# A change to a kernel

A Trainium2 kernel in Tile for eight cores. Each change is traced through the code before it is run; then its result is given, and at the end why.

## The inputs

From the reference program:

~~~python
D_MODEL = 1024
BATCH = 1
SEQ = 1024
DEPTH = 1
HEAD_DIM = 64
MIX_WIDTH = D_MODEL
A_HEADS = (MIX_WIDTH // 2) // HEAD_DIM
A_KV_HEADS = 2
A_GROUP = A_HEADS // A_KV_HEADS
B_HEADS = (MIX_WIDTH // 2) // HEAD_DIM
WINDOW = 128
BLOCK = 128
D_FF = 4 * D_MODEL
EPS = 1e-6
A_Q_W = A_HEADS * HEAD_DIM
A_KV_W = A_KV_HEADS * HEAD_DIM
B_W = B_HEADS * HEAD_DIM
IN_SPLITS = tuple(np.cumsum([A_Q_W, A_KV_W, A_KV_W, B_W, B_W, B_W]).tolist())
IN_WIDTH = A_Q_W + 2 * A_KV_W + 3 * B_W + B_HEADS
kernel_name = "hybrid_swa_sinks_fox_sqrelu"
_drawn_inputs = setup_float32
def setup_float32(seed: int = 0) -> dict:
    key = jax.random.key(0)
    ks = jax.random.split(key, 14)
    f32 = jnp.float32
    x = jax.random.normal(ks[0], (BATCH, SEQ, D_MODEL), f32)
    attn_norm_g = 1.0 + 0.02 * jax.random.normal(ks[1], (D_MODEL,), f32)
    w_in = jax.random.normal(ks[2], (D_MODEL, IN_WIDTH), f32) * D_MODEL ** -0.5
    b_forget = 2.0 + 0.5 * jax.random.normal(ks[3], (B_HEADS,), f32)
    q_norm_a = 1.0 + 0.02 * jax.random.normal(ks[4], (HEAD_DIM,), f32)
    k_norm_a = 1.0 + 0.02 * jax.random.normal(ks[5], (HEAD_DIM,), f32)
    sink_logits = 0.5 * jax.random.normal(ks[6], (A_HEADS,), f32)
    q_norm_b = 1.0 + 0.02 * jax.random.normal(ks[7], (HEAD_DIM,), f32)
    k_norm_b = 1.0 + 0.02 * jax.random.normal(ks[8], (HEAD_DIM,), f32)
    w_out = jax.random.normal(ks[9], (MIX_WIDTH, D_MODEL), f32) * MIX_WIDTH ** -0.5
    mlp_norm_g = 1.0 + 0.02 * jax.random.normal(ks[10], (D_MODEL,), f32)
    w_up = jax.random.normal(ks[11], (D_MODEL, D_FF), f32) * D_MODEL ** -0.5
    w_down = jax.random.normal(ks[12], (D_FF, D_MODEL), f32) * D_FF ** -0.5
    return {"x": x, "attn_norm_g": attn_norm_g, "w_in": w_in, "b_forget": b_forget,
            "q_norm_a": q_norm_a, "k_norm_a": k_norm_a, "sink_logits": sink_logits,
            "q_norm_b": q_norm_b, "k_norm_b": k_norm_b, "w_out": w_out,
            "mlp_norm_g": mlp_norm_g, "w_up": w_up, "w_down": w_down}
def setup_float32(seed=0):
    import zlib
    import numpy as np
    out = dict(_drawn_inputs(seed))
    spreads = {}
    factors = {'attn_norm_g': 4.898,
     'q_norm_a': 8.0,
     'k_norm_a': 8.0,
     'q_norm_b': 8.0,
     'k_norm_b': 8.0,
     'mlp_norm_g': 8.97,
     'sink_logits': 8.0}
    for name, (base, spread) in spreads.items():
        noise = np.random.default_rng([zlib.crc32(name.encode()), seed]).standard_normal(out[name].shape)
        drawn = base * np.exp(spread * noise) if base else spread * noise
        out[name] = __import__('jax').numpy.asarray(drawn.astype(out[name].dtype))
    for name, factor in factors.items():
        out[name] = (out[name] * factor).astype(out[name].dtype)
    return out
def setup_inputs():
    return {k: jnp.asarray(v).astype(jnp.bfloat16) for k, v in setup_float32(0).items()}
~~~

## The kernel

This version passes the check below. Lines that stand in the diff are not repeated here, as marked.

~~~python
# ... lines 1 to 7 stand in the diff
ALU = mybir.AluOpType
ACT = mybir.ActivationFunctionType
AX = mybir.AxisListType
P = 128
NB = 8
GROUPS = [list(range(8))]
NEG = -1.0e30
EPS = 1e-6
# ... lines 16 to 21 stand in the diff
    ident = np.eye(P, dtype=np.float32)
    causal = np.where(k <= q, 0.0, NEG).astype(np.float32)
    tri = (q <= k).astype(np.float32)
    ones = np.ones((P, P), np.float32)
    cst = np.concatenate([ident, causal, causal.T, tri, ones], 1)
    ab = np.zeros((8, P, 4 * P), np.float32)
    for h in range(8):
        s = 2.0 ** -(h + 1)
# ... lines 30 to 36 stand in the diff
    pid_g = nc.gpsimd.partition_id()
    cst_np, ab_np = tables()
    cst_d = nc.inline_tensor(cst_np, name="cst_tab")
    ab_d = nc.inline_tensor(ab_np, name="ab_tab")
    x = ins["x"][0]
    w_in = ins["w_in"].rearrange("(c p) e -> p c e", p=P)
    w_out = ins["w_out"]
    w_up = ins["w_up"].rearrange("(c p) e -> p c e", p=P)
    w_down = ins["w_down"].rearrange("(c p) e -> p c e", p=P)
    out = outs[0][0]
    nc.scalar.preload_act_table_set("natural_log_exp_and_others")
    from contextlib import ExitStack
    with ExitStack() as st:
        cp = st.enter_context(tc.sbuf_pool(name="const", bufs=1))
# ... lines 51 to 84 stand in the diff
                out=sb[:, o : o + 1],
                in_=ins[n][bass.ds(pid_g, 1)].rearrange("(o f) -> o f", o=1).broadcast_to([P, 1]),
            )
# ... lines 88 to 97 stand in the diff
                nc.sync.dma_start(
                    out=wo[64 * z : 64 * z + 64, 2 * j : 2 * j + 2, :],
                    in_=w_out[z * 512 + j * 128 : z * 512 + (j + 1) * 128, :].rearrange("(r p) e -> p r e", p=64),
                )
        wu = [wp.tile([P, 8, 512], BF, name=f"wu{j}", tag=f"wu{j}") for j in range(8)]
        for j in range(8):
            for c in range(0, 8, 2):
                nc.sync.dma_start(
                    out=wu[j][:, c : c + 2, :], in_=w_up[:, c : c + 2, j * 512 : (j + 1) * 512]
                )
# ... lines 108 to 141 stand in the diff
        nc.gpsimd.tensor_copy(g2f[:], g2[:])
        gqf = cp.tile([64, 2], F32, name="gqf")
# ... lines 144 to 162 stand in the diff
        nc.gpsimd.memset(spsum[:], 0.0)
        recv = [cp.tile([64, 8, P], BF, name=f"recv{h}") for h in range(2)]
        S = {}
# ... lines 166 to 183 stand in the diff
            nc.scalar.activation(out=r[:], in_=pj[:, 400:401], func=ACT.Ln, scale=1.0 / 1024, bias=epsb[:])
            nc.scalar.activation(out=r[:], in_=r[:], func=ACT.Exp, scale=-0.5)
            v = sp.tile([P, 1], F32, name="v")
            nc.vector.tensor_scalar(
                out=v[:], in0=pj[:, 400:401], scalar1=64 * EPS / 1024, scalar2=64 * EPS * EPS,
                op0=ALU.mult, op1=ALU.add,
            )
            sq = sp.tile([P, 256], F32, name="sq")
            nc.scalar.activation(out=sq[:], in_=pj[:, 0:256], func=ACT.Square)
            rs = sp.tile([P, 4], F32, name="rs")
            nc.vector.tensor_reduce(
                out=rs[:], in_=sq[:].rearrange("p (g d) -> p g d", g=4), axis=AX.X, op=ALU.add
            )
            nc.scalar.activation(out=rs[:], in_=rs[:], func=ACT.Ln, bias=v[:])
            nc.scalar.activation(out=rs[:], in_=rs[:], func=ACT.Exp, scale=-0.5)
            ts = tsrc[i % 2]
            nc.vector.tensor_tensor(
                out=ts[:, :, 0:64],
                in0=pj[:, 0:256].rearrange("p (g d) -> p g d", g=4),
                in1=rs[:].unsqueeze(2).broadcast_to([P, 4, 64]),
                op=ALU.mult,
            )
            z = sp.tile([P, 1], F32, name="z")
            nc.vector.tensor_scalar(
                out=z[:], in0=pj[:, 384:385], scalar1=r[:], scalar2=sbf[:, 1:2], op0=ALU.mult, op1=ALU.add
            )
            nc.scalar.activation(
                out=vab[:, i, :, 0:64], in_=pj[:, 256:384].rearrange("p (g d) -> p g d", g=2),
                func=ACT.Copy, scale=r[:],
            )
            a = sp.tile([P, 1], F32, name="a")
            nc.scalar.activation(out=a[:], in_=z[:], func=ACT.Abs)
            nc.scalar.activation(out=a[:], in_=a[:], func=ACT.Exp, scale=-1.0)
            nc.scalar.activation(out=a[:], in_=a[:], func=ACT.Ln, bias=1.0)
            spl = sp.tile([P, 1], F32, name="spl")
            nc.vector.scalar_tensor_tensor(
                out=spl[:], in0=z[:], scalar=0.0, in1=a[:], op0=ALU.min, op1=ALU.subtract
            )
            hl = sp.tile([P, 4], FP, name="hl")
            nc.vector.tensor_copy(hl[:, 0:1], spl[:])
            nc.vector.tensor_tensor(out=hl[:, 1:2], in0=spl[:], in1=hl[:, 0:1], op=ALU.subtract)
            if i > 0:
                nc.gpsimd.tensor_copy(hl[:, 2:3], spsum[:])
                nc.gpsimd.tensor_tensor(out=hl[:, 3:4], in0=spsum[:], in1=hl[:, 2:3], op=ALU.subtract)
            nc.gpsimd.tensor_tensor(out=spsum[:], in0=spsum[:], in1=spl[:], op=ALU.add)
            S[i]["hl"] = hl
        def C(i):
            hl = S[i]["hl"]
            cps = ps.tile([P, 512], F32, name="cps", tag="misc", bufs=2)
            c1 = cps[:, 0:1]
            nc.tensor.matmul(c1, tri, hl[:, 0:1], start=True, stop=False)
            nc.tensor.matmul(c1, tri, hl[:, 1:2], start=False, stop=(i == 0))
            if i > 0:
                nc.tensor.matmul(c1, ones, hl[:, 2:3], start=False, stop=False)
# ... lines 238 to 247 stand in the diff
            ts = tsrc[i % 2]
# ... lines 249 to 257 stand in the diff
            lo = 0 if i > 0 else 1
            blks = [("A", s) for s in range(lo, 2)] + [("B", j) for j in range(i + 1)]
            return [blks[a : a + 4] for a in range(0, len(blks), 4)], lo
        def S1(i):
            t0 = slice(i * P, (i + 1) * P)
            chs, lo = chunks(i)
            mx = sp.tile([P, 4], F32, name="mx")
            mb = []
            for ci, ch in enumerate(chs):
                s = ps.tile([P, 512], F32, name="s", tag="s", bufs=4)
                nA = sum(1 for t, _ in ch if t == "A")
# ... lines 269 to 275 stand in the diff
                if bl:
                    b0, b1 = bl[0], bl[-1]
                    has_d = b1 == i
                    nc.tensor.matmul(
                        s[:, nA * P : (nA + len(bl)) * P], qT[0:67, 0, t0], kT[0:67, 0, b0 * P : (b1 + 1) * P],
                        start=True, stop=not has_d,
                    )
# ... lines 283 to 289 stand in the diff
                if bl:
                    nc.vector.reduce_max(mx[:, ci : ci + 1], s[:, nA * P : (nA + len(bl)) * P], axis=AX.X)
                    mb.append(ci)
            mg = maug[i % 2]
            nc.vector.tensor_scalar(
                out=mg[:, 1, 64:65], in0=mx[:, 3:4], scalar1=sbf[:, 0:1], scalar2=-1.0 / 64, op0=ALU.max, op1=ALU.mult
            )
            if len(mb) > 1:
                nc.vector.reduce_max(mx[:, mb[0] : mb[0] + 1], mx[:, mb[0] : mb[-1] + 1], axis=AX.X)
            nc.vector.tensor_scalar(
                out=mg[:, 0, 64:65], in0=mx[:, mb[0] : mb[0] + 1], scalar1=-1.0 / 64, scalar2=None, op0=ALU.mult
            )
            nc.scalar.activation(
                out=es[i % 2][:, 0:1], in_=mg[:, 1, 64:65], func=ACT.Exp, scale=64.0, bias=sbf[:, 0:1]
            )
        def M(i):
            t0 = slice(i * P, (i + 1) * P)
            mg = maug[i % 2]
            tm = ps.tile([P, 2, P], FP, name="tm", tag="misc", bufs=2)
            for s in range(2):
                nc.tensor.transpose(tm[:, s, :], mg[:, s, :], idf[:])
            nc.vector.tensor_copy(qT[64:65, :, t0], tm[64:65, :, :])
        def S2(i):
            t0 = slice(i * P, (i + 1) * P)
            chs, lo = chunks(i)
            S[i]["p"] = {}
            for ci, ch in enumerate(chs):
                s = ps.tile([P, 4, P], F32, name="s2", tag="s", bufs=4)
                for b, (t, j) in enumerate(ch):
# ... lines 319 to 325 stand in the diff
                        )
                    else:
                        nc.tensor.matmul(
# ... lines 329 to 335 stand in the diff
                    S[i]["p"][tj] = p[:, b, :]
        def PV(i):
            lo = 0 if i > 0 else 1
            pt = S[i]["p"]
# ... lines 340 to 348 stand in the diff
            mix = sp.tile([P, 2, 64], BF, name="mix")
            nc.vector.tensor_tensor(
                out=mix[:], in0=acc[:, :, 0:64], in1=den[:].unsqueeze(2).broadcast_to([P, 2, 64]), op=ALU.mult
            )
            del S[i]
            return mix
        R = {}
        def OPT(h):
# ... lines 357 to 368 stand in the diff
                )
                for r in range(8):
                    nc.tensor.matmul(
                        po[:, c, :], wo[:, r, c * P : (c + 1) * P], mT[:, r, :], start=False, stop=(r == 7)
                    )
            hs = slice(h * 64, h * 64 + 64)
            hT = R["hT"]
            nc.vector.tensor_tensor(
                out=hT[:, h, :, :], in0=po[:], in1=g2f[:].unsqueeze(2).broadcast_to([P, 8, 64]), op=ALU.mult
            )
            nc.scalar.copy(R["x1T"][:, :, hs], po[:])
            nc.scalar.activation(out=R["sqT"][:, :, hs], in_=po[:], func=ACT.Square)
        def U(h, j, tag):
            pu = ps.tile([P, 4, 64], F32, name="pu", tag=tag)
            for f in range(4):
                for c in range(8):
                    nc.tensor.matmul(
# ... lines 386 to 492 stand in the diff
~~~

## The check

Each version is built for the chip and then run in the instruction-level simulator with its race detector on. The run must end, and the outputs must be finite and agree with the reference within bounds. A version can fail by a data race, a semaphore race, a deadlock, NaN or inf, wrong values, a read of memory that it has not written, or a refusal by the build. The simulator fills memory that was never written with NaN and refuses most reads of bytes that still belong to an earlier tile. Tile gives a tile its slot at its first write; tiles of one tag take their slots in the order in which the code first writes them, while other ready work may be reordered; a deadlock over slots is found when the kernel is built.

## Change 1, to the kernel above

~~~diff
--- before.py
+++ after.py
@@ -1,7 +1,10 @@
+import ml_dtypes
 import numpy as np
 import concourse.bass as bass
 import concourse.tile as tile
 from concourse import mybir
+from concourse.kernels.custom_comms.operand import get_peer_info
+from concourse.libnrt import PhysicalAddress, logical_to_physical_core_id
 F32 = mybir.dt.float32
 BF = mybir.dt.bfloat16
 FP = mybir.dt.float16
@@ -16,6 +19,9 @@
 PE = mybir.EngineType.PE
 def input_shard_spec():
     return {}
+def core_on_chip(arm, r):
+    lg = arm.logical - arm.logical % 8 + r
+    return PhysicalAddress.from_phys(logical_to_physical_core_id(lg, arm.node_id_4), node_id=arm.node_id_4)
 def tables():
     q = np.arange(P)[:, None]
     k = np.arange(P)[None, :]
@@ -30,7 +36,7 @@
         diag = np.where(k <= q, -s * (q - k), NEG)
         prev = np.where(k > q, -s * (q + P - k), NEG)
         ab[h] = np.concatenate([prev, diag, prev.T, diag.T], 1)
-    return cst, ab.astype(np.float32)
+    return cst.astype(ml_dtypes.bfloat16), ab.astype(ml_dtypes.bfloat16)
 def kernel(tc, ins, outs):
     nc = tc.nc
     pid_s = nc.sync.partition_id()
@@ -51,34 +57,39 @@
         wp = st.enter_context(tc.sbuf_pool(name="wts", bufs=1))
         sp = st.enter_context(tc.sbuf_pool(name="work", bufs=2))
         ps = st.enter_context(tc.psum_pool(name="ps", bufs=1))
-        p1x = ExitStack()
-        p1 = p1x.enter_context(tc.sbuf_pool(name="ph1", bufs=1))
-        xlo = p1.tile([P, 4, 1024], BF, name="xlo")
+        xlo = wp.tile([P, 4, 1024], BF, name="xlo", tag="xlo")
         xhi = wp.tile([P, 4, 1024], BF, name="xhi", tag="wd1_2")
         xb = [(xlo if i < 4 else xhi)[:, i % 4, :] for i in range(NB)]
+        cst = cp.tile([P, 5 * P], BF, name="cst")
+        wraw = wp.tile([P, 8, 512], BF, name="wraw", tag="wd1_3")
+        g1 = cp.tile([P, 8], BF, name="g1")
         nc.sync.dma_start(out=xb[0], in_=x[0:P, :])
-        cst = p1.tile([P, 5 * P], F32, name="cst")
-        nc.scalar.dma_start(out=cst[:], in_=cst_d[:, :])
-        wraw = wp.tile([P, 8, 512], BF, name="wraw", tag="wd1_3")
-        for off, src in (
-            (0, 1280 + pid_s * 64),
-            (64, 512 + (pid_s // 4) * 64),
-            (128, 768 + pid_s * 64),
-            (192, pid_s * 64),
-            (256, 640 + (pid_s // 4) * 64),
-            (320, 1792 + pid_s * 64),
-        ):
-            nc.sync.dma_start(out=wraw[:, :, off : off + 64], in_=w_in[:, :, bass.ds(src, 64)])
-        nc.sync.dma_start(out=wraw[:, :, 384:385], in_=w_in[:, :, bass.ds(2304 + pid_s, 1)])
-        g1 = cp.tile([P, 8], BF, name="g1")
         nc.scalar.dma_start(out=g1[:], in_=ins["attn_norm_g"].rearrange("(c p) -> p c", p=P))
+        nc.sync.dma_start(out=cst[:, 0:P], in_=cst_d[:, 0:P])
+        w_b = ins["w_in"][:, 768:2304].rearrange("(c p) (g h e) -> p c g h e", p=P, g=3, h=8)
+        w_kva = ins["w_in"][:, 512:768].rearrange("(c p) (g h e) -> p c g h e", p=P, g=2, h=2)
+        wslot = wraw[:, :, 0:384].rearrange("p c (g u e) -> p c g u e", g=3, u=2)
+        for c0 in (0, 4):
+            cs = slice(c0, c0 + 4)
+            for g in range(3):
+                nc.sync.dma_start(
+                    out=wslot[:, cs, g, 0, :], in_=w_in[:, cs, bass.ds(768 + 512 * g + pid_s * 64, 64)]
+                )
+            for g in range(2):
+                nc.sync.dma_start(
+                    out=wslot[:, cs, 1 + g, 1, :], in_=w_in[:, cs, bass.ds(512 + 128 * g + (pid_s // 4) * 64, 64)]
+                )
+            nc.sync.dma_start(out=wslot[:, cs, 0, 1, :], in_=w_in[:, cs, bass.ds(pid_s * 64, 64)])
+            if c0 == 0:
+                nc.sync.dma_start(out=wraw[:, :, 384:385], in_=w_in[:, :, bass.ds(2304 + pid_s, 1)])
         for i in range(1, NB):
             nc.sync.dma_start(out=xb[i], in_=x[i * P : (i + 1) * P, :])
         gq = cp.tile([64, 4], BF, name="gq")
         for o, n in enumerate(("q_norm_b", "q_norm_a", "k_norm_b", "k_norm_a")):
             nc.scalar.dma_start(out=gq[:, o : o + 1], in_=ins[n].rearrange("(p o) -> p o", o=1))
-        ab32 = p1.tile([P, 4 * P], F32, name="ab32")
-        nc.gpsimd.dma_start(out=ab32[:], in_=ab_d[bass.ds(pid_g, 1), :, :].rearrange("o p f -> (o p) f"))
+        nc.gpsimd.dma_start(out=cst[:, P:], in_=cst_d[:, P:])
+        abm = cp.tile([P, 4 * P], BF, name="abm")
+        nc.gpsimd.dma_start(out=abm[:], in_=ab_d[bass.ds(pid_g, 1), :, :].rearrange("o p f -> (o p) f"))
         sb = cp.tile([P, 2], BF, name="sb")
         for o, n in enumerate(("sink_logits", "b_forget")):
             nc.gpsimd.dma_start(
@@ -88,10 +99,10 @@
         g2 = cp.tile([P, 8], BF, name="g2")
         nc.scalar.dma_start(out=g2[:], in_=ins["mlp_norm_g"].rearrange("(c p) -> p c", p=P))
         xown = cp.tile([P, 1024], BF, name="xown")
-        for i in range(NB):
-            nc.gpsimd.dma_start(
-                out=xown[16 * i : 16 * i + 16, :], in_=x[bass.ds(i * P + pid_g * 16, 16), :]
-            )
+        nc.sync.dma_start(
+            out=xown[:],
+            in_=x.rearrange("(i r a) d -> r i a d", i=8, r=8)[bass.ds(pid_s, 1)].rearrange("o i a d -> (o i) a d"),
+        )
         wo = wp.tile([P, 8, 1024], BF, name="wo")
         for j in range(4):
             for z in range(2):
@@ -108,34 +119,42 @@
         wd = [[wp.tile([P, 8, 512], BF, name=f"wd{h}_{j}", tag=f"wd{h}_{j}") for j in range(4)] for h in range(2)]
         for h in range(2):
             for j in range(4):
-                for c in range(0, 8, 4):
+                for c in range(0, 8, 2):
                     nc.sync.dma_start(
-                        out=wd[h][j][:, c : c + 4, :],
-                        in_=w_down[:, j * 8 + c : j * 8 + c + 4, h * 512 : (h + 1) * 512],
+                        out=wd[h][j][:, c : c + 2, :],
+                        in_=w_down[:, j * 8 + c : j * 8 + c + 2, h * 512 : (h + 1) * 512],
                     )
         epsb = cp.tile([P, 1], F32, name="epsb")
         nc.vector.memset(epsb[:], EPS)
-        idb = cp.tile([P, P], BF, name="idb")
-        nc.vector.tensor_copy(idb[:], cst[:, 0:P])
+        onesb = cp.tile([P, 1], BF, name="onesb")
+        nc.vector.memset(onesb[:], 1.0)
+        kT = cp.tile([P, 2, 1024], FP, name="kT")
+        qT = cp.tile([P, 2, 1024], FP, name="qT")
+        nc.vector.memset(qT[64:67, 0, :], 64.0)
+        nc.vector.memset(qT[64:67, 1, :], 0.0)
+        nc.vector.memset(qT[64:65, 0, :], 0.0)
+        vab = cp.tile([P, NB, 2, 65], BF, name="vab")
+        nc.vector.memset(vab[:, :, :, 64:65], 1.0)
+        idb = cst[:, 0:P]
         idf = cp.tile([P, P], FP, name="idf")
-        nc.vector.tensor_copy(idf[:], cst[:, 0:P])
+        nc.vector.tensor_copy(idf[:], idb)
         g1f = cp.tile([P, 8], F32, name="g1f")
         nc.vector.tensor_copy(g1f[:], g1[:])
-        win = p1.tile([P, 8, 385], FP, name="win")
+        win = cp.tile([P, 8, 385], FP, name="win")
         for c in range(8):
-            nc.vector.tensor_scalar(
-                out=win[:, c, :], in0=wraw[:, c, 0:385], scalar1=g1f[:, c : c + 1], scalar2=None, op0=ALU.mult
-            )
-        cmask = cp.tile([P, 2 * P], BF, name="cmask")
-        nc.gpsimd.tensor_copy(cmask[:], cst[:, P : 3 * P])
+            if c % 2 == 0:
+                nc.vector.tensor_scalar(
+                    out=win[:, c, :], in0=wraw[:, c, 0:385], scalar1=g1f[:, c : c + 1], scalar2=None, op0=ALU.mult
+                )
+            else:
+                nc.scalar.activation(
+                    out=win[:, c, :], in_=wraw[:, c, 0:385], func=ACT.Copy, scale=g1f[:, c : c + 1]
+                )
+        cmask = cst[:, P : 3 * P]
         tro = cp.tile([P, 2 * P], FP, name="tro")
         nc.gpsimd.tensor_copy(tro[:], cst[:, 3 * P : 5 * P])
         tri = tro[:, 0:P]
         ones = tro[:, P : 2 * P]
-        onesb = cp.tile([P, 1], BF, name="onesb")
-        nc.gpsimd.memset(onesb[:], 1.0)
-        abm = cp.tile([P, 4 * P], BF, name="abm")
-        nc.gpsimd.tensor_copy(abm[:], ab32[:])
         sbf = cp.tile([P, 2], F32, name="sbf")
         nc.gpsimd.tensor_copy(sbf[:], sb[:])
         g2f = cp.tile([P, 8], F32, name="g2f")
@@ -144,19 +163,12 @@
         nc.vector.scalar_tensor_tensor(
             out=gqf[:], in0=gq[:, 0:2], scalar=8.0, in1=gq[:, 2:4], op0=ALU.mult, op1=ALU.mult
         )
-        kT = cp.tile([P, 2, 1024], FP, name="kT")
-        qT = cp.tile([P, 2, 1024], FP, name="qT")
-        nc.gpsimd.memset(qT[64:67, 0, :], 64.0)
-        nc.gpsimd.memset(qT[64:67, 1, :], 0.0)
-        nc.gpsimd.memset(qT[64:65, 0, :], 0.0)
-        vab = cp.tile([P, NB, 2, 65], BF, name="vab")
-        nc.gpsimd.memset(vab[:, :, :, 64:65], 1.0)
         tsrc = [cp.tile([P, 4, P], FP, name=f"tsrc{i}") for i in range(2)]
         maug = [cp.tile([P, 2, P], FP, name=f"maug{i}") for i in range(2)]
         es = [cp.tile([P, 2], F32, name=f"es{i}") for i in range(2)]
         for i in range(2):
             nc.gpsimd.memset(tsrc[i][:], 0.0)
-            nc.gpsimd.memset(tsrc[i][:, 0:2, 64:65], 64.0)
+            nc.gpsimd.memset(tsrc[i][:, 2:4, 64:65], 64.0)
             nc.gpsimd.memset(maug[i][:], 0.0)
             nc.gpsimd.memset(es[i][:], 0.0)
         spsum = cp.tile([P, 1], F32, name="spsum")
@@ -166,18 +178,22 @@
         def T(i):
             tp = ps.tile([P, 8, P], BF, name="tp", tag="tp")
             for c in range(8):
-                nc.tensor.transpose(tp[:, c, :], xb[i][:, c * P : (c + 1) * P], idb[:])
+                nc.tensor.transpose(tp[:, c, :], xb[i][:, c * P : (c + 1) * P], idb)
             xT = sp.tile([P, 8, P], BF, name="xT")
             nc.vector.tensor_copy(xT[:, 0:4, :], tp[:, 0:4, :])
             nc.scalar.copy(xT[:, 4:8, :], tp[:, 4:8, :])
             sqx = sp.tile([P, 8, P], BF, name="sqx")
             nc.gpsimd.tensor_tensor(out=sqx[:], in0=xT[:], in1=xT[:], op=ALU.mult)
             S[i] = dict(xT=xT, sqx=sqx)
-        def J(i):
-            xT, sqx = S[i]["xT"], S[i]["sqx"]
+        def J1(i):
             pj = ps.tile([P, 512], F32, name="pj", tag="pj")
-            for c in range(8):
-                nc.tensor.matmul(pj[:, 0:385], xT[:, c, :], win[:, c, :], start=(c == 0), stop=(c == 7))
+            S[i]["pj"] = pj
+            for c in range(6):
+                nc.tensor.matmul(pj[:, 0:385], S[i]["xT"][:, c, :], win[:, c, :], start=(c == 0), stop=False)
+        def J2(i):
+            xT, sqx, pj = S[i]["xT"], S[i]["sqx"], S[i]["pj"]
+            for c in range(6, 8):
+                nc.tensor.matmul(pj[:, 0:385], xT[:, c, :], win[:, c, :], start=False, stop=(c == 7))
             for c in range(8):
                 nc.tensor.matmul(pj[:, 400:401], sqx[:, c, :], onesb[:], start=(c == 0), stop=(c == 7))
             r = sp.tile([P, 1], F32, name="r")
@@ -238,10 +254,10 @@
                 nc.tensor.matmul(c1, ones, hl[:, 3:4], start=False, stop=True)
             ts = tsrc[i % 2]
             nc.vector.tensor_scalar(
-                out=ts[:, 0, 65:66], in0=c1, scalar1=-1.0 / 64, scalar2=None, op0=ALU.mult
+                out=ts[:, 2, 65:66], in0=c1, scalar1=-1.0 / 64, scalar2=None, op0=ALU.mult
             )
             nc.vector.scalar_tensor_tensor(
-                out=ts[:, 0, 66:67], in0=c1, scalar=-1.0 / 64, in1=ts[:, 0, 65:66], op0=ALU.mult, op1=ALU.subtract
+                out=ts[:, 2, 66:67], in0=c1, scalar=-1.0 / 64, in1=ts[:, 2, 65:66], op0=ALU.mult, op1=ALU.subtract
             )
         def Q(i):
             t0 = slice(i * P, (i + 1) * P)
@@ -249,9 +265,9 @@
             tq = ps.tile([P, 4, P], FP, name="tq", tag="misc", bufs=2)
             for s in range(4):
                 nc.tensor.transpose(tq[:, s, :], ts[:, s, :], idf[:])
-            nc.scalar.copy(kT[0:67, :, t0], tq[0:67, 0:2, :])
+            nc.scalar.copy(kT[0:67, :, t0], tq[0:67, 2:4, :])
             nc.vector.tensor_tensor(
-                out=qT[0:64, :, t0], in0=tq[0:64, 2:4, :], in1=gqf[:].unsqueeze(2).broadcast_to([64, 2, P]),
+                out=qT[0:64, :, t0], in0=tq[0:64, 0:2, :], in1=gqf[:].unsqueeze(2).broadcast_to([64, 2, P]),
                 op=ALU.mult,
             )
         def chunks(i):
@@ -269,7 +285,7 @@
                 bl = [j for t, j in ch if t == "B"]
                 if nA:
                     a0 = (i - 1 + lo) * P
-                    nc.tensor.matmul(s[:, 0 : nA * P], idb[:], abm[:, lo * P : 2 * P], start=True, stop=False)
+                    nc.tensor.matmul(s[:, 0 : nA * P], idb, abm[:, lo * P : 2 * P], start=True, stop=False)
                     nc.tensor.matmul(
                         s[:, 0 : nA * P], qT[0:67, 1, t0], kT[0:67, 1, a0 : (i + 1) * P], start=False, stop=True
                     )
@@ -283,7 +299,7 @@
                     if has_d:
                         e = nA + len(bl)
                         nc.tensor.matmul(
-                            s[:, (e - 1) * P : e * P], idb[:], cmask[:, 0:P], start=False, stop=True
+                            s[:, (e - 1) * P : e * P], idb, cmask[:, 0:P], start=False, stop=True
                         )
                 if nA:
                     nc.vector.reduce_max(mx[:, 3:4], s[:, 0 : nA * P], axis=AX.X)
@@ -319,7 +335,7 @@
                     if t == "A":
                         kb = i - 1 + j
                         nc.tensor.matmul(
-                            s[:, b, :], idb[:], abm[:, (2 + j) * P : (3 + j) * P], start=True, stop=False
+                            s[:, b, :], idb, abm[:, (2 + j) * P : (3 + j) * P], start=True, stop=False
                         )
                         nc.tensor.matmul(
                             s[:, b, :], kT[0:67, 1, kb * P : (kb + 1) * P], qT[0:67, 1, t0], start=False, stop=True
@@ -329,7 +345,7 @@
                             s[:, b, :], kT[0:67, 0, j * P : (j + 1) * P], qT[0:67, 0, t0], start=True, stop=(j < i)
                         )
                         if j == i:
-                            nc.tensor.matmul(s[:, b, :], idb[:], cmask[:, P : 2 * P], start=False, stop=True)
+                            nc.tensor.matmul(s[:, b, :], idb, cmask[:, P : 2 * P], start=False, stop=True)
                 p = sp.tile([P, 4, P], BF, name="p", bufs=6)
                 nc.scalar.activation(out=p[:, 0 : len(ch), :], in_=s[:, 0 : len(ch), :], func=ACT.Exp)
                 for b, tj in enumerate(ch):
@@ -340,9 +356,9 @@
             accf = ps.tile([P, 512], F32, name="acc", tag="misc", bufs=2)
             acc = accf[:, 0:130].rearrange("p (g d) -> p g d", g=2)
             for s in range(lo, 2):
-                nc.tensor.matmul(acc[:, 0, :], pt["A", s], vab[:, i - 1 + s, 0, :], start=(s == lo), stop=(s == 1))
+                nc.tensor.matmul(acc[:, 0, :], pt["A", s], vab[:, i - 1 + s, 1, :], start=(s == lo), stop=(s == 1))
             for j in range(i + 1):
-                nc.tensor.matmul(acc[:, 1, :], pt["B", j], vab[:, j, 1, :], start=(j == 0), stop=(j == i))
+                nc.tensor.matmul(acc[:, 1, :], pt["B", j], vab[:, j, 0, :], start=(j == 0), stop=(j == i))
             den = sp.tile([P, 2], F32, name="den")
             nc.vector.tensor_tensor(out=den[:], in0=acc[:, :, 64], in1=es[i % 2][:], op=ALU.add)
             nc.vector.reciprocal(den[:], den[:])
@@ -357,12 +373,12 @@
             rT = ps.tile([P, 8, 64], BF, name="rT", tag="tp")
             for r in range(8):
                 nc.tensor.transpose(rT[:, r, :], recv[h][:, r, :], idb[0:64, 0:64])
-            mT = R["p2"].tile([P, 8, 64], BF, name=f"mT{h}")
+            mT = sp.tile([P, 8, 64], BF, name=f"mT{h}", tag="mT")
             nc.vector.tensor_copy(mT[:], rT[:])
             R["mT", h] = mT
         def OP(h):
             mT = R["mT", h]
-            po = ps.tile([P, 8, 64], F32, name="po", tag="pj")
+            po = ps.tile([P, 8, 64], F32, name="po", tag="tp")
             for c in range(8):
                 nc.tensor.matmul(
                     po[:, c, :], xown[:, c * P : (c + 1) * P], idb[:, h * 64 : h * 64 + 64], start=True, stop=False
@@ -386,107 +402,127 @@
                         pu[:, f, :], wu[j][:, c, f * P : (f + 1) * P], R["hT"][:, h, c, :],
                         start=(c == 0), stop=(c == 7),
                     )
-            rl = R["p2"].tile([P, 4, 64], F32, name="rl", tag="rl", bufs=2)
+            rl = sp.tile([P, 4, 64], F32, name="rl", tag="rl", bufs=2)
             nc.scalar.activation(out=rl[:], in_=pu[:], func=ACT.Relu)
             nc.vector.scalar_tensor_tensor(
-                out=R["hid"][j][:, :, h * 64 : h * 64 + 64], in0=pu[:], scalar=0.0, in1=rl[:],
+                out=R["hid"][:, j, :, h * 64 : h * 64 + 64], in0=pu[:], scalar=0.0, in1=rl[:],
                 op0=ALU.max, op1=ALU.mult,
             )
-        def X1(p2):
+        def X1():
+            R["tail"] = tail = wp.tile([P, 8, 1024], BF, name="tail", tag="wo")
             xt = ps.tile([P, 8, P], BF, name="xt", tag="misc", bufs=2)
             for c in range(8):
-                nc.tensor.transpose(xt[:, c, :], R["x1T"][:, c, :], idb[:])
-            x1 = p2.tile([P, 1024], BF, name="x1")
-            nc.vector.tensor_copy(x1[:], xt[:].rearrange("p c d -> p (c d)"))
+                nc.tensor.transpose(xt[:, c, :], R["x1T"][:, c, :], idb)
+            nc.vector.tensor_copy(tail[:, 0, :], xt[:].rearrange("p c d -> p (c d)"))
             ssp = ps.tile([P, 512], F32, name="ssp", tag="misc", bufs=2)
             for c in range(8):
                 nc.tensor.matmul(ssp[:, 0:1], R["sqT"][:, c, :], onesb[:], start=(c == 0), stop=(c == 7))
-            r2 = p2.tile([P, 1], F32, name="r2")
+            r2 = sp.tile([P, 1], F32, name="r2")
             nc.vector.tensor_scalar(
                 out=r2[:], in0=ssp[:, 0:1], scalar1=1.0 / 1024, scalar2=EPS, op0=ALU.mult, op1=ALU.add
             )
             nc.vector.reciprocal(r2[:], r2[:])
-            R["x1"], R["r2"] = x1, r2
+            R["r2"] = r2
+        def send(i):
+            mix = PV(i)
+            h = i // 4
+            incs[h] += cc.remote_dma_broadcast_einops(
+                recv[h][16 * (i % 4) : 16 * (i % 4) + 16, :, :],
+                mix[:].rearrange("p g d -> p (g d)"),
+                remote_sem=cc.sems[h],
+                rearrange="R (S a) f -> S a R f",
+            )
+            if i in (3, 7):
+                cc.wait_inc(cc.sems[h], incs[h], acquire=[recv[h][:]])
+        utags = ["pj", "tp"]
+        def U0(j):
+            U(0, j, utags[j % 2])
         with tc.manual_schedule(engines={PE}):
             with tc.collective(replica_groups=GROUPS, shared_outs=[recv[0][:], recv[1][:]], sems=2) as cc:
                 incs = [0, 0]
                 T(0)
-                utags = ["tp", "pj"]
-                un = 0
                 for s in range(10):
                     if s < NB:
-                        J(s)
+                        J1(s)
+                    elif s == 8:
+                        R["hid"] = wp.tile([P, 8, 4, P], BF, name="hid", tag="xlo")
+                        U0(0)
                     else:
-                        if s == 8:
-                            OP(0)
-                        U(0, un, utags[un % 2])
-                        un += 1
+                        U0(3)
+                        U0(4)
+                    if 0 <= s - 1 < NB:
+                        C(s - 1)
                     if 0 <= s - 2 < NB:
                         M(s - 2)
-                        S2(s - 2)
+                    if s < NB:
+                        J2(s)
+                    elif s == 8:
+                        U0(1)
+                    else:
+                        U0(5)
                     if 0 <= s - 1 < NB:
                         Q(s - 1)
+                    if s == 7:
+                        R["hT"] = sp.tile([P, 2, 8, 64], BF, name="hT", bufs=1)
+                        R["x1T"] = sp.tile([P, 8, P], BF, name="x1T", bufs=1)
+                        R["sqT"] = sp.tile([P, 8, P], BF, name="sqT", bufs=1)
+                        OPT(0)
+                    if 0 <= s - 2 < NB:
+                        S2(s - 2)
+                    if s == 7:
+                        OP(0)
                     if s + 1 < NB:
                         T(s + 1)
-                    if s == 7:
-                        p1x.close()
-                        p2 = st.enter_context(tc.sbuf_pool(name="ph2", bufs=1, reuse_waits="tile"))
-                        R["p2"] = p2
-                        R["hT"] = p2.tile([P, 2, 8, 64], BF, name="hT")
-                        R["x1T"] = p2.tile([P, 8, P], BF, name="x1T")
-                        R["sqT"] = p2.tile([P, 8, P], BF, name="sqT")
-                        R["hid"] = [p2.tile([P, 4, P], BF, name=f"hid{j}") for j in range(8)]
-                        OPT(0)
+                    if s == 8:
+                        U0(2)
                     if 0 <= s - 1 < NB:
                         S1(s - 1)
+                    if s == 9:
+                        U0(6)
                     if 0 <= s - 2 < NB:
-                        i = s - 2
-                        mix = PV(i)
-                        h = i // 4
-                        incs[h] += cc.remote_dma_broadcast_einops(
-                            recv[h][16 * (i % 4) : 16 * (i % 4) + 16, :, :],
-                            mix[:].rearrange("p g d -> p (g d)"),
-                            remote_sem=cc.sems[h],
-                            rearrange="R (S a) f -> S a R f",
-                        )
-                        if i in (3, 7):
-                            cc.wait_inc(cc.sems[h], incs[h], acquire=[recv[h][:]])
-                    if s < NB:
-                        C(s)
-                while un < 8:
-                    U(0, un, utags[un % 2])
-                    un += 1
+                        send(s - 2)
+                U0(7)
                 OPT(1)
                 OP(1)
                 for j in range(8):
                     U(1, j, utags[j % 2])
                     if j == 2:
-                        X1(p2)
-            yh = [p2.tile([P, 512], BF, name=f"yh{h}") for h in range(2)]
-            every = [wp.tile([P, 8, 512], BF, name=f"every{h}", tag=f"wu{h}") for h in range(2)]
-            for h in range(2):
-                pd = ps.tile([P, 512], F32, name="pd", tag="s", bufs=4)
-                for fb in range(32):
-                    nc.tensor.matmul(
-                        pd[:], R["hid"][fb // 4][:, fb % 4, :], wd[h][fb // 8][:, fb % 8, :],
-                        start=(fb == 0), stop=(fb == 31),
+                        X1()
+            tail = R["tail"]
+            every = [wp.tile([P, 2, 8, 256], BF, name=f"every{h}", tag=f"wu{h}") for h in range(2)]
+            with tc.collective(replica_groups=GROUPS, shared_outs=[e[:] for e in every], sems=4) as c2:
+                for q in range(4):
+                    pd = ps.tile([P, 512], F32, name="pd", tag="s", bufs=4)
+                    for fb in range(32):
+                        nc.tensor.matmul(
+                            pd[:, 0:256],
+                            R["hid"][:, fb // 4, fb % 4, :],
+                            wd[q // 2][fb // 8][:, fb % 8, (q % 2) * 256 : (q % 2) * 256 + 256],
+                            start=(fb == 0), stop=(fb == 31),
+                        )
+                    yq = tail[:, 1, q * 256 : (q + 1) * 256]
+                    nc.vector.scalar_tensor_tensor(
+                        out=yq, in0=pd[:, 0:256], scalar=R["r2"][:], in1=tail[:, 0, q * 256 : (q + 1) * 256],
+                        op0=ALU.mult, op1=ALU.add,
                     )
-                nc.vector.scalar_tensor_tensor(
-                    out=yh[h][:], in0=pd[:], scalar=R["r2"][:], in1=R["x1"][:, h * 512 : (h + 1) * 512],
-                    op0=ALU.mult, op1=ALU.add,
-                )
-        with tc.collective(replica_groups=GROUPS, shared_outs=[e[:] for e in every], sems=2) as c2:
-            incs = []
-            for h in range(2):
-                incs.append(
-                    c2.remote_dma_broadcast_einops(
-                        every[h][:], yh[h][:], remote_sem=c2.sems[h], repeat="R p f -> S p R f"
-                    )
-                )
-            for h in range(2):
-                c2.wait_inc(c2.sems[h], incs[h], acquire=[every[h][:]])
+                    ev = every[q // 2][:, q % 2]
+                    for arm in tc.SwitchCoreId([mybir.EngineType.Pool]):
+                        rank = arm.logical % 8
+                        base = core_on_chip(arm, 0)
+                        peer = get_peer_info(arm.pa, base)
+                        mask = peer.peer_dma_mask
+                        c2.remote_dma(
+                            ev[:, rank, :], yq, remote_sem=c2.sems[q],
+                            pid=peer.peer_pid, routing_id=peer.peer_routing_id, dma_engine_mask=mask,
+                        )
+                        if rank == 0:
+                            n = 0
+                            for r in range(8):
+                                src = core_on_chip(arm, r)
+                                n += bin(get_peer_info(src, base).peer_dma_mask).count("1")
+                            c2.wait_inc(c2.sems[q], n, acquire=[ev])
         ov = out.rearrange("(i r a) d -> r i a d", i=8, r=8)
-        for h in range(2):
+        for q in range(4):
             for r in range(8):
                 eng = nc.sync if r % 2 else nc.scalar
-                eng.dma_start(out=ov[r][:, :, h * 512 : (h + 1) * 512], in_=every[h][:, r, :])
+                eng.dma_start(out=ov[r][:, :, q * 256 : (q + 1) * 256], in_=every[q // 2][:, q % 2, r, :])
~~~

### Trace

1. Inventory, in the diff's order.
 - Imports; `core_on_chip` maps rank r to a physical address; `tables()` returns bf16.
 - Loads: pool `ph1` goes; `xlo` moves to `wp` tag "xlo"; `cst`, `win` and `abm` are in `cp`; `wraw` columns are re-laid through `wslot`; `xown` becomes one sync DMA; `wd` loads come in pairs.
 - Setup: `idb` and `cmask` become slices of `cst`; memsets move to VectorE; odd chunks of `win` go to ScalarE; `tsrc` column 64 is set in slots 2:4.
 - `J` splits into `J1` (c 0..5) and `J2`; `C`, `Q` and `PV` use new slot indices.
 - `OP` puts `po` on PSUM tag "tp"; `hid` takes tag "xlo", `tail` takes tag "wo", and `hT`, `x1T`, `sqT`, `mT`, `rl`, `r2` go to `sp`.
 - The PE order is rewritten. The final exchange becomes four quarters inside `SwitchCoreId`, with four semaphores.

2. Do the columns of `wraw` still match their readers? `wslot` is (g, u, e), so offset = 128g + 64u. The columns are 0 q_b (768), 64 q_a, 128 k_b (1280), 192 k_a (512), 256 v_b (1792), 320 v_a (640). `kT` takes `tq[0:67, 2:4, :]`, which is k_b then k_a; `qT` takes slots 0:2, q_b then q_a, matching `gqf`. Branch A uses `vab[:, i - 1 + s, 1, :]` = v_a; branch B uses index 0 = v_b. `C` writes `ts[:, 2, 65:66]`, the k_b slot. Core 5: 768+320, 512+64 and 2304+5 are the same sources as before. Both `cs` halves are loaded, and column 384 is loaded for all c. The layout is consistent.

3. Are the constants written before their reads? `cst[:, 0:P]` comes by sync and `cst[:, P:]` by GpSimd, both bf16 to bf16, so there is no cast. The old code cast the same values to bf16. -1e30 is finite in bf16. `idb[0:64, 0:64]` slices an AP. `w_b` and `w_kva` are unused and their factors divide: 3·8·64 = 1536 and 2·2·64 = 256.

4. `xown`: the source is [8, 16, 1024] against a [128, 1024] tile. Row i·128 + pid·16 + a goes to partition 16i + a, as before. The same shape pair appears in `out=ov[r][...]`. The merged `(o i)` has o = 1.

5. Does SBUF fit? Bytes per partition, padded to 32.
 - `cp`: cst 1280, abm 1024, xown 2048, kT 4096, qT 4096, vab 2080, idf 256, win 6176, tro 512, tsrc 2048, maug 1024, recv 4096 = 28736. Eleven 32-byte tiles and two `es` add 416: 29152.
 - `wp`: xlo 8192, wo 16384, wu 65536, wd 65536 = 155648. `xhi` and `wraw` live in wd slots.
 - `sp`: xT 4096, sqx 4096, sq 2048, p 6144, mix 512, mT 2048, rl 2048, hT, x1T and sqT 6144, ten small pairs 640 = 27776.
 - Sum 212576 against about 212,800: a little over 200 bytes remain. The Trainium skill gives about 208 KiB usable after the descriptor scratch, so the total fits narrowly.

6. PSUM banks: tp 1, pj 1, s 4, misc 2 = 8. Trip s=0: `J1(0)`, `J2(0)`, `T(1)`. Trip s=3: `J1(3)`, `C(2)` with `hl` from `J2(2)`, `M(1)`, `J2(3)`, `Q(2)`, `S2(1)`, `T(4)`, `S1(2)`, send 1. Between `J1` and `J2` PE writes only misc banks, so the open pj group keeps its written bits. The column-400 group starts after c==7 has closed the first. The next pj tile waits for the readers.

7. Could "tp" or "pj" deadlock at the turn? At s=7, `T(7)` was in trip 6; `OPT(0)` takes tp, its mT copy frees it, then `OP(0)` takes tp. At s=8, `U0(0)` takes pj after J2(7)'s readers, and `U0(1)` takes tp after the three readers of `po`. Trip 9 alternates tp, pj, tp, pj; `U0(7)` takes tp, then `OPT(1)`, `OP(1)`. Every earlier tile's last reader depends only on earlier PE work. `wait_inc` for half 0 comes at s=5, before OPT(0).

8. Reused slots. `hid` needs 8·4·128·2 = 8192 bytes, as `xlo`; the last `xlo` reader is T(3), long before U0(0). `tail` takes wo's slot, first written in `X1` after j==2, when OP(1) has read `wo`. `every[0]` and `every[1]` take wu0 and wu1, last read by U(1,0) and U(1,1). No cycle appears.

9. `maug`, `es` and `tsrc` parity: Q(2) reads `tsrc[0]` at s=3 and J2(4) overwrites it at s=4. S1(2) writes `es[0]` at s=3, PV(2) reads it at s=4, and S1(4) comes at s=5. Ordered by reader and by tile dependency.

10. ScalarE for odd `win` chunks is an ACTIVATE Copy with a [P,1] scale, SBUF to SBUF, legal for that engine. In the tail, `pd[:, 0:256]` is one bank's half, and 32 matmuls with flags at fb 0 and 31 are one group; q=3 reads `wd[1]` columns 256:512. The arithmetic is right.

11. Who receives the quarters? The old lines were `c2.remote_dma_broadcast_einops(every[h][:], ..., repeat="R p f -> S p R f")` and an unconditional `c2.wait_inc(...)` on every core. The new lines take `base = core_on_chip(arm, 0)`, `peer = get_peer_info(arm.pa, base)` and one `c2.remote_dma(ev[:, rank, :], yq, ...)`. The target is rank 0 for every sender. Rank 5 sends its 256 columns to `ev[:, 5, :]` on core 0; nobody sends to core 5.

12. On core 0, eight slices arrive per quarter. n sums the mask bits of all eight sources, and each quarter has its own semaphore, so a wait cannot be met by another quarter's increments. `acquire=[ev]` precedes the output reads there. The bodies of `remote_dma` and `get_peer_info` are not printed.

13. Does anything confine the output to core 0? The output loop stands outside the switch: `eng.dma_start(out=ov[r][...], in_=every[q // 2][:, q % 2, r, :])` runs for q 0..3 and r 0..7 on all cores. On cores 1 to 7 no `wait_inc` runs and no write lands in `every`. The 8192 bytes at wu0 and wu1 there still hold `w_up` columns, the earlier tile's data. `shared_outs` announces the buffers and stores nothing in them. Those cores therefore read bytes of an earlier tile on every schedule; if the read were let through, their outputs would be weights instead of results.

14. Weighing. Layout, PSUM order and slot reuse close. The space total closes by a little over 200 bytes, with builder reservations unseen. The certain fault is step 13: seven of eight cores read `every` without a write, met at the first output DMA on those cores, before any comparison. What remains open is whether cores other than 0 are held to the same reads and outputs. The forecast is a refused read of another tile's data, with wrong values on cores 1 to 7 as the next possibility and a pass if only core 0 counts.

Verdict before the run: it reads memory that it has not written, or goes out of bounds (chance of passing: 42 in 100).

### Result

The version read memory that it had not written, or went out of bounds.

~~~text
concourse.bass_interp.WorkerFailure: Worker process crashed during simulation: 7 (exit code 1)
Worker 7 raised RuntimeError: Attempt to read data for sbuf tensor every0_2028 (id: 198) accessed memory that's potentially conflicting with
- wu0_163 (line 113, id: 17)
~~~

## Trying a fix

Steps 11 and 13 found this fault: worker 7 is a core to which nobody sends, every0_2028 is its unwritten every[0], and wu0_163 is the w_up tile whose data is still in that slot. Every core runs the output loop, so every core needs each quarter and its count.

~~~diff
--- before.py
+++ after.py
@@ -507,19 +507,8 @@
                     )
                     ev = every[q // 2][:, q % 2]
-                    for arm in tc.SwitchCoreId([mybir.EngineType.Pool]):
-                        rank = arm.logical % 8
-                        base = core_on_chip(arm, 0)
-                        peer = get_peer_info(arm.pa, base)
-                        mask = peer.peer_dma_mask
-                        c2.remote_dma(
-                            ev[:, rank, :], yq, remote_sem=c2.sems[q],
-                            pid=peer.peer_pid, routing_id=peer.peer_routing_id, dma_engine_mask=mask,
-                        )
-                        if rank == 0:
-                            n = 0
-                            for r in range(8):
-                                src = core_on_chip(arm, r)
-                                n += bin(get_peer_info(src, base).peer_dma_mask).count("1")
-                            c2.wait_inc(c2.sems[q], n, acquire=[ev])
+                    n = c2.remote_dma_broadcast_einops(
+                        ev, yq, remote_sem=c2.sems[q], repeat="R p f -> S p R f"
+                    )
+                    c2.wait_inc(c2.sems[q], n, acquire=[ev])
         ov = out.rearrange("(i r a) d -> r i a d", i=8, r=8)
         for q in range(4):
~~~

Each quarter now reaches slice R of `ev` on all eight cores, and each core's output reads wait for that quarter's own count. The form is that of the old halves, with 256 columns instead of 512; SBUF use is unchanged. New risks are the broadcast from a slice of `tail` into a slice of `every`, and a race or wrong values hidden behind the refused read. Both weigh little against a traced layout. Chance of passing: 82 in 100.

The patched version passed the check.

The pass confirms that all eight cores may read `every` once each quarter is pushed to all of them; the patched version was not run on a chip. It cures the fault and keeps the four quarters with a semaphore each. It gives up the gather to rank 0 and the per-core switch. Storing the output only on core 0 is another place to mend.

## Why change 1 failed

The rule that decides the case is the check's own: the simulator refuses most reads of bytes that still belong to an earlier tile, these output DMAs' reads among them, and each core is held to this for itself. `wait_inc` only declares that a semaphore will gain a count, and the join of the switch pads the other arms' counts up to the largest; waiting therefore delays the reads but writes nothing. Before the change, the broadcast wrote every slice on every core.

On a chip (not run) the unwritten read would only copy stale weights to outputs on cores 1 to 7; core 0 receives its eight slices in the failing version too. So the checker objects, as far as only core 0 counts.

The trace in hindsight. The forecast was right, and steps 11 and 13 decided it. One side remark is false. Step 3 says "The old code cast the same values to bf16"; that holds for `idb`, `cmask` and `abm`, but `idf` and `tro` were copied from fp32 straight to fp16 (values 0 and 1, so no harm). The recounts hold: 212576 bytes, a little over 200 left, eight PSUM banks. Step 14's doubt is settled for the reads: worker 7 is held to the read check. The patched version does not settle whether the outputs of cores 1 to 7 are compared, since it gives every core the full result. The narrow space sum did not stop the build. Step 12 rested on helper bodies not printed; step 13's remark on `shared_outs` was inferred.

To carry over. When an all-to-all push becomes a gather to one rank, list which cores still read the receive buffer after the switch, and who writes those bytes on each of them; a declared or padded count is not a write.
